# A change to a kernel

A Trainium2 kernel in raw Bass. Each change is traced through the code before it is run; then its result is given, and at the end why.

## The inputs

From the reference program:

~~~python
D_MODEL = 1024
BATCH = 1
SEQ = 1024
DEPTH = 2
DEC_BATCH = 8
DEC_SEQ = 1
PAST_LEN = 8192
PAGE_SIZE = 128
N_EVEN = (DEPTH + 1) // 2
N_ODD = DEPTH // 2
D_MIX = D_MODEL
D_HALF = D_MIX // 2
H_A = 4
DV_A = D_HALF // H_A
DK_A = DV_A // 2
GLA_RANK = 16
GLA_TAU = 16.0
H_B = 4
DV_B = D_HALF // H_B
DK_B = DV_B // 2
ROPE_BASE = 10000.0
H_C = 4
DK_C = D_HALF // H_C
DV_C = D_HALF // H_C
D_RG = D_HALF
RG_BLOCKS = 8
RG_BW = D_RG // RG_BLOCKS
RG_C = 8.0
CONV_W = 4
D_FF = (8 * D_MODEL + 3 * 256 - 1) // (3 * 256) * 256
CHUNK = 64
EPS = 1e-6
EVEN_SIZES = (H_A * DK_A, H_A * DK_A, H_A * DV_A, D_HALF, GLA_RANK,
              H_B * DK_B, H_B * DK_B, H_B * DV_B, D_HALF)
ODD_SIZES = (H_C * DK_C, H_C * DK_C, H_C * DV_C, H_C, H_C, H_C * DV_C, D_RG, D_RG)
D_IN_EVEN = sum(EVEN_SIZES)
D_IN_ODD = sum(ODD_SIZES)
kernel_name = "hybrid_gla_retnet_mlstm_rglru_step"
~~~

The reference program's inputs, by name, type and shape:

~~~text
x_prompt: float32 [1, 1024, 1024]
x_sample: float32 [8, 1, 1024]
state_gla: float32 [1, 8, 4, 64, 128]
state_ret: float32 [1, 8, 4, 64, 128]
state_mlstm_C: float32 [1, 8, 4, 128, 128]
state_mlstm_n: float32 [1, 8, 4, 128]
state_mlstm_m: float32 [1, 8, 4]
state_rglru_h: float32 [1, 8, 512]
state_rglru_conv: float32 [1, 8, 3, 512]
norm_mix: float32 [2, 1024]
norm_ffn: float32 [2, 1024]
norm_final: float32 [1024]
even_w_in: float32 [1, 1024, 3088]
even_w_lr: float32 [1, 16, 256]
even_b_lr: float32 [1, 256]
even_gn_gla: float32 [1, 512]
even_gn_ret: float32 [1, 512]
even_w_out: float32 [1, 1024, 1024]
odd_w_in: float32 [1, 1024, 3080]
ml_b_i: float32 [1, 4]
ml_b_f: float32 [1, 4]
odd_gn_ml: float32 [1, 512]
rg_conv_w: float32 [1, 4, 512]
rg_conv_b: float32 [1, 512]
rg_w_r: float32 [1, 8, 64, 64]
rg_b_r: float32 [1, 512]
rg_w_i: float32 [1, 8, 64, 64]
rg_b_i: float32 [1, 512]
rg_lam: float32 [1, 512]
odd_w_out: float32 [1, 1024, 1024]
ffn_w_up: float32 [2, 1024, 5632]
ffn_w_down: float32 [2, 2816, 1024]
~~~

## The kernel

This version passes the check below. Parts that the changes do not touch are left out, as marked.

~~~python
from contextlib import ExitStack
import numpy as np
import concourse.bass as bass
from concourse import mybir
F32 = mybir.dt.float32
F32R = mybir.dt.float32r
ALU = mybir.AluOpType
ACT = mybir.ActivationFunctionType
P = 128
D = 1024
KT = D // P
TP = 1024
NS = 8
NT = TP + NS
DFF = 2816
NF = DFF // P
NG = NF // 2
EPS = 1e-6
TAU = 16.0
HD = 128
DK = 64
# ... lines 22 to 25 left out
A, B = 0, 1
W = (512, 520)
C = 128
NC = 4
R0, R1, REF = 31, 95, 63
B_IN, B_OUT, B_FFN = 0, 24, 32
NB = B_FFN + 3 * NF
PC = {}
def _columns():
    at = 0
# ... lines 36 to 39 left out
        at += n
    return at
# ... lines 42 to 55 stand in the diff
                    add(("nrv", N_FFN[L, X]))
                add(("up", L, X, g, q))
                if q % 2:
                    add(("hh", L, X, g, q // 2))
                if q == 2:
                    add(("hl", L, X, g, 0))
                for s in at.get((g, q), ()):
# ... lines 63 to 71 stand in the diff
                        for s in at.get((g, 4), ()):
# ... lines 73 to 103 stand in the diff
            for ph in range(3):
                g, q = places[ph]
                at.setdefault((g + places[3][c], q), []).append((kind, X, c, ph))
        at.setdefault((places[0][0] + places[3][NC], places[0][1]), []).append((kind, X, NC, 0))
        return at
    def out(L, X, n, after):
        for m in range(KT):
            add(("out", L, X, m))
            if m:
                add(("xs", n, m - 1))
            for s in after.get(m, ()):
                add(s)
        add(("xs", n, KT - 1))
    def merge(*ds):
        at = {}
        for d in ds:
            for k, v in d.items():
                at.setdefault(k, []).extend(v)
        return at
    def mix(L, X):
        return [("mx", L, X, h) for h in range(8)]
# ... lines 125 to 166 left out
    at = {}
# ... lines 168 to 199 left out
        at = {}
# ... lines 201 to 207 left out
    def rows(X):
        return {(0, 0): [("r1", X, 0)], (0, 1): [("r1", X, 1)], (0, 2): [("r1", X, 2)], (1, 0): [("p1", X)]}
    projections(A, 4, recurrent(A))
    ffn(0, B, 5, merge(rows(A), scan("s1", A, ((0, 2), (0, 4), (1, 1), (1, 2, 4, 6, 8))),
                       {(9, 0): mix(1, A)[0:2], (9, 1): mix(1, A)[2:4], (9, 2): mix(1, A)[4:6], (9, 3): mix(1, A)[6:8]}))
    out(1, A, 6, {2: [("nrm", 5), ("nrv", 5)]})
# ... lines 214 to 227 stand in the diff
        it = order()
        self.u, self.bank, self.free, self.ev, self.evac = {}, {}, {}, {}, {}
        self.blocks, self.blk = [], {}
        used = [None] * 4
        count = {"D": 0, "A": 0}
        cur = 0
        n_units = 0
        src_first, src_end = [], []
        down = {}
        self.rs_end = {}
        rs_cur = {A: 0, B: 0}
        for x in it:
# ... lines 240 to 254 stand in the diff
            cur += nb
            self.u[x] = u
            self.bank[u] = b
            before = {"D": 0, "A": 0}
            for n in range(b, b + nb):
                if used[n] is not None:
                    e, c = self.ev[used[n]]
# ... lines 262 to 267 stand in the diff
            self.evac[x] = count[e]
            if k in ("sm", "in", "up"):
                rs_cur[X] = count[e]
            new = []
            if k == "sm":
                new = [("sm", x[1])]
            elif k == "in":
                new = [NB * x[1] + x[3]]
            elif k == "out":
                new = [NB * x[1] + B_OUT + x[3]]
# ... lines 278 to 292 stand in the diff
                    at = NB * x[1] + B_FFN + (8 + g * 6 if g < NG - 1 else 4 + (NG - 1) * 6)
                    new = [at, at + 1]
# ... lines 295 to 305 left out
        self.end = src_end
        self.n_units = n_units
        after = {}
# ... lines 309 to 318 left out
        assert sum(1 for x in out if x[0] == "w") == len(self.blocks)
    def done(self, x):
        return self.u[x] + 1
def build(nc, a, o):
    pl = Plan()
    ctx = ExitStack()
    with ctx:
        top = [nc.sbuf_base + (-nc.sbuf_base) % 64]
        def at(name, shape, dt, offset):
            return nc.alloc_sbuf_tensor_at(name, shape, dt, offset=offset, align_bytes=16)
# ... lines 329 to 335 left out
        U = KT * W[B] * 4
        RB = W[B] * 4
        rP, rQ, rSA, rSB = region(2 * U), region(2 * U), region(3 * U), region(3 * U)
        wreg = region(4 * 8192)
        wh = [at(f"wh{s}", [P, D], F32R, wreg + 8192 * s) for s in range(4)]
        wl = [at(f"wl{s}", [P, D], F32R, wreg + 8192 * s + 4096) for s in range(4)]
        wr = [at(f"wr{s}", [P, D], F32, wreg + 8192 * s + 4096) for s in range(4)]
        cc, par = sb("cc", NCC), sb("par", NPC)
        rs = [sb("rsA", W[A]), sb("rsB", W[B])]
# ... lines 345 to 347 left out
        S, Cn = at("S", [P, 512], F32, sreg), at("Cn", [P, 516], F32, sreg)
        mreg = region(4 * 180)
        kreg = region(4 * 40)
        xhA, xlA = at("xh0", [P, KT * W[A]], F32R, rP), at("xl0", [P, KT * W[A]], F32R, rP + U)
        xhB0, xlB0 = at("xh1", [P, KT * W[B]], F32R, rQ), at("xl1", [P, KT * W[B]], F32R, rQ + U)
# ... lines 353 to 358 stand in the diff
        hidh = at("hidh", [P, 4 * W[B]], F32R, rQ)
        hidl = at("hidl", [P, 4 * W[B]], F32R, rQ + 4 * RB)
        hf = at("hf", [P, 4 * W[B]], F32, rQ + 4 * RB)
# ... lines 362 to 364 left out
        for (L, X), b in sbase.items():
# ... lines 366 to 385 left out
        GS = tw("GS", 512, 27136)
# ... lines 387 to 392 left out
        vb = at("vb", [P, 8], F32, mreg + 688)
# ... lines 394 to 429 left out
        ps = ctx.enter_context(nc.psum_tensor("ps", [P, 8, 512], F32))
        def sem(name):
            return ctx.enter_context(nc.semaphore(name))
        s_w = [sem(f"w{s}") for s in range(4)]
        x_in = [sem(f"x_in{m}") for m in range(KT)]
        s_rsw = [sem(f"rsw{n}") for n in range(2)]
        s_prep = [sem(f"prep{X}") for X in (A, B)]
        s_ret = [sem(f"ret{X}") for X in (A, B)]
        s_rgc = [sem(f"rgc{X}") for X in (A, B)]
        (s_const, s_par, s_warm, s_smp, s_smp1, s_odd, s_st0, s_ss0, s_st1, s_ss1, s_rgo, s_y) = (sem(n) for n in (
# ... lines 440 to 445 stand in the diff
            "si", "sr", "hh", "hl", "ga", "mh", "ml", "fin"))
        (s_lf, s_ln, s_lg, s_fx, s_cos, s_rot, s_glr) = (sem(n) for n in ("lf", "ln", "lg", "fx", "cos", "rot", "glr"))
        (s_sc, s_tr, s_kt, s_o, s_kv, s_p, s_m, s_on, s_st, s_var, s_e, s_tok, s_std, s_qk, s_F) = (sem(n) for n in (
            "sc", "tr", "kt", "o", "kv", "p", "m", "on", "st", "var", "e", "tok", "std", "qk", "F"))
        (s_qt, s_pk, s_km, s_kvs, s_sf, s_sn, s_qo, s_q1, s_qm, s_q2, s_qm2, s_q3, s_q4, s_qx) = (sem(n) for n in (
            "qt", "pk", "km", "kvs", "sf", "sn", "qo", "q1", "qm", "q2", "qm2", "q3", "q4", "qx"))
        (s_ra, s_rb, s_rp, s_rc, s_re, s_pt, s_pa, s_pw) = (sem(n) for n in (
            "ra", "rb", "rp", "rc", "re", "pt", "pa", "pw"))
        (s_bc, s_ty, s_kt1, s_in, s_o1, s_ar, s_my, s_pp, s_y1, s_v1, s_d, s_tk1, s_it, s_s1) = (sem(n) for n in (
            "bc", "ty", "kt1", "in", "o1", "ar", "my", "pp", "y1", "v1", "d", "tk1", "it", "s1"))
        (s_xc, s_lam, s_lam2, s_th, s_rat, s_rsq, s_ru) = (sem(n) for n in ("xc", "lam", "lam2", "th", "rat", "rsq", "ru"))
# ... lines 457 to 465 stand in the diff
            return t[:, j * W[X]:(j + 1) * W[X]]
        def cut(ap, X):
            return ap if X == A else ap.rearrange("p (c w) -> p c w", c=2)
        def bank(b, X, first=0, end=P):
# ... lines 470 to 472 left out
        def heads(t, X, first, n, lo, hi, e=slice(0, P)):
# ... lines 474 to 481 left out
        def source_ready(eng, n, m):
            X = NORMS[n][0]
# ... lines 484 to 492 stand in the diff
            return 16 if L == 0 else 36
        def side_by_side(s):
# ... lines 495 to 503 left out
        def _(sp):
# ... lines 505 to 522 left out
            def transfer(name, m=None):
# ... lines 524 to 584 left out
                elif name == "smp1out":
                    sp.wait_ge(s_sn1, NS)
                    sp.dma_start(o["ss_odd"].rearrange("b p n -> p b n"),
# ... lines 588 to 593 stand in the diff
                    sp.wait_ge(s_unit, pl.done(("out", 0, A, KT - 1)))
                sp.wait_ge(s_evd, pl.evac["in", 0, X, j])
# ... lines 596 to 599 left out
            def final(m):
                sp.wait_ge(s_fin, m + 2)
                src = x[A][:].rearrange("p (m t) -> p m t", m=KT)
                sp.dma_start(o["yT"][:, m:m + 2, 0:W[A]], src[:, m:m + 2, :]).then_inc(s_y, 16)
            def final_half(c):
                src = x[B][:].rearrange("p (m t) -> p m t", m=KT)
                for m in range(0, KT, 2):
                    sp.wait_ge(s_fin, KT * (1 + c) + m + 2)
                    sp.dma_start(o["yT"][:, m:m + 2, 512 + 260 * c:772 + 260 * c],
                                 src[:, m:m + 2, 260 * c:260 * c + 260]).then_inc(s_y, 16)
            for k, *v in pl.items:
                if k == "w":
                    weights(v[0])
                elif k == "dma":
# ... lines 614 to 619 stand in the diff
                    final_half(v[0])
            sp.wait_ge(s_st0, 16)
            sp.wait_ge(s_ss0, 16)
            sp.wait_ge(s_st1, 32)
            sp.wait_ge(s_ss1, 48)
# ... lines 625 to 627 left out
        def _(pe):
            started = set()
            def banks_free(u):
                ge(pe, s_evd, pl.free[u]["D"])
                ge(pe, s_eva, pl.free[u]["A"])
            def weights_ready(u):
                for n in pl.blk[u]:
                    pe.wait_ge(s_hi, n + 1)
                    if n < 3:
                        pe.wait_ge(s_lod, n + 1)
                    else:
                        pe.wait_ge(s_lo, n - 2)
# ... lines 640 to 648 stand in the diff
                s, b = pl.blk[u][0] % 4, pl.bank[u]
                sh, sl = src
# ... lines 651 to 685 left out
            def on_x(u, X, n, cols):
                fresh = None
                if n not in started:
                    started.add(n)
                    fresh = lambda k: x_tile_ready(n, k)
                dense(u, X, cols, split_of(n), fresh)
            def on_mix(u, L, X):
# ... lines 693 to 728 stand in the diff
                pe.wait_ge(s_acce, 6)
                pe.matmul(ps[:, 6, 0:260], ones, rs[B][:, 0:260], start=True, stop=False)
# ... lines 731 to 926 left out
            for it in pl.items:
                k, *v = it
                u = pl.u.get(it)
                if it == ("sm", 0, A):
# ... lines 931 to 936 stand in the diff
                    norm_half_first()
                elif k == "nx":
# ... lines 939 to 983 left out
        def _(act):
            def weights_hi(n):
                w = block_cols(n)
                act.wait_ge(s_w[n % 4], 16 * (n // 4 + 1))
                raw, hi = wr[n % 4][:, 0:w], wh[n % 4][:, 0:w]
                if w == KT * 16:
                    raw, hi, _ = side_by_side(n % 4)
                act.activation(hi, raw, ACT.Copy).then_inc(s_hi, 1)
# ... lines 992 to 1002 stand in the diff
                ge(act, s_acc, KT * (n - 1) + m - 1)
                act.activation(sq[m % 2][:, 0:W[X]], src, ACT.Square).then_inc(s_sq, 1)
            def x_first(m):
                act.wait_ge(x_in[m], 16)
                act.activation(tile(xhA, m, A), tile(xraw[A], m, A), ACT.Copy, scale=pcol("gmix0", m)).then_inc(s_xh, 1)
# ... lines 1008 to 1010 left out
            def half_square(c, m):
# ... lines 1012 to 1014 left out
                act.wait_ge(s_evd, pl.evac["dh", c, B, m])
                if c and m > 5:
                    act.wait_ge(s_nrme, 1)
# ... lines 1018 to 1023 stand in the diff
                if c == 0:
                    act.activation(rs[B][:, e], ps[:, 6, 0:260], ACT.Sqrt, bias=pcol("eps"), scale=1.0 / D).then_inc(s_rse, 1)
# ... lines 1026 to 1083 left out
            def mix_hi(L, X, h):
# ... lines 1085 to 1094 left out
                dst, src = tile(mixh[L, X], h, X), tile(vm[L, X], h, X)
                if L == 0 or h < 4:
                    act.activation(dst, src, ACT.Copy, scale=pcol(f"gn{L}", h)).then_inc(s_mh, 1)
                else:
                    act.activation(dst, src, ACT.Copy).then_inc(s_mh, 1)
            def hidden_gate(it, X, q):
                act.wait_ge(s_evd, pl.evac[it])
# ... lines 1102 to 1108 stand in the diff
                if i == 0:
                    act.wait_ge(s_ra, X + 1)
                    act.activation(BB[X][0:4, 0:W[X]], BB[X][0:4, 0:W[X]], ACT.Exp, scale=-1.0)
                    act.drain()
                    act.activation(BB[X][0:4, 0:W[X]], BB[X][0:4, 0:W[X]], ACT.Ln, bias=1.0).then_inc(s_rb, 1)
                elif i == 2 and X == B:
                    act.wait_ge(s_rc, 2)
                    act.activation(rsm[0:4, :], rsm[0:4, :], ACT.Exp).then_inc(s_re, 1)
            def mlstm_columns(X):
                act.wait_ge(s_pt, X + 1)
                src = ps[:, 4, :].rearrange("p (c r) -> p c r", c=NC)
# ... lines 1120 to 1174 left out
            for it in pl.items:
                k, *v = it
                if k == "w":
                    weights_hi(v[0])
                elif k == "x0":
# ... lines 1180 to 1185 stand in the diff
                    norm_half(v[0])
                elif k == "xs":
# ... lines 1188 to 1225 left out
        def _(pool):
            def weights_lo(n):
# ... lines 1228 to 1232 left out
                if w == KT * 16:
                    raw, hi, lo = side_by_side(n % 4)
                pool.tensor_tensor(lo, raw, hi.bitcast(F32), ALU.subtract).then_inc(s_lo, 1)
            def x_squares(n, m):
# ... lines 1237 to 1240 left out
                if m == 0:
                    ge(pool, s_evd, pl.rs_end[n])
# ... lines 1243 to 1248 stand in the diff
                    return
# ... lines 1250 to 1256 stand in the diff
            def rotate(X, q):
                j = (2, 3, 6, 7)[q]
                pool.wait_ge(s_prep[X], 64)
                pool.wait_ge(s_evd, pl.evac["in", 0, X, j])
# ... lines 1261 to 1331 left out
            def rows(X):
                pool.wait_ge(s_ra, X + 1)
                pool.memset(RW[X][:], 0.0)
                pool.tensor_copy(h3(sel[X][0:4, :]), bcast(ident[0:4, 0:4], P))
                pool.memset(vt[X][:].rearrange("p (h n) -> p h n", h=4)[:, :, HD:HD + 1], 1.0)
                pool.drain()
                pool.sem_inc(s_rp, 1)
# ... lines 1339 to 1355 left out
            for k, *v in pl.items:
                if k == "w":
# ... lines 1358 to 1363 stand in the diff
                    rotate(*v)
                elif k == "s0i":
# ... lines 1366 to 1382 left out
        def _(v):
            def by_rs(it, dst, X, scale=None):
                u = pl.u[it]
                v.wait_ge(s_unit, u + 1)
                src = bank(pl.bank[u], X)
                if scale is None:
                    mm = v.tensor_tensor(cut(dst, X), src, cut(rs[X][:], X), ALU.mult)
                else:
                    mm = v.scalar_tensor_tensor(cut(dst, X), src, scale, cut(rs[X][:], X), ALU.mult, ALU.mult)
# ... lines 1392 to 1398 stand in the diff
                if n == 1:
# ... lines 1400 to 1405 stand in the diff
                raw, hi, lo = wr[n][:, 0:w], wh[n][:, 0:w], wl[n][:, 0:w]
                if w == KT * 16:
                    raw, hi, lo = side_by_side(n)
                v.tensor_tensor(lo, raw, hi.bitcast(F32), ALU.subtract).then_inc(s_lod, 1)
# ... lines 1410 to 1562 left out
            def gla_sample_end(i):
# ... lines 1564 to 1572 left out
                else:
# ... lines 1574 to 1578 left out
                    v.tensor_tensor(osb[:], osb[:], ors[:], ALU.mult)
                    v.drain()
# ... lines 1581 to 1588 stand in the diff
                else:
                    v.tensor_tensor(lo, src, hi, ALU.subtract).then_inc(s_ml, 1)
            def accumulate(it, L, X, m):
# ... lines 1592 to 1594 left out
                v.wait_ge(s_unit, u + 1)
                t = cut(tile(x[X], m, X), X)
                v.tensor_tensor(t, bank(pl.bank[u], X), t, ALU.add).then_inc(s_evd, 1)
            def up(it, L, X, g, q, n):
                if q % 2 == 0:
# ... lines 1600 to 1605 stand in the diff
                    v.wait_ge(s_sr, n)
                    v.wait_ge(s_unit, u + 1)
                    t = (2 * (g % 2) + q // 2) * W[X]
                    v.tensor_tensor(cut(hf[:, t:t + W[X]], X), bank(pl.bank[u], X), cut(sq[q // 2][:, 0:W[X]], X),
                                    ALU.mult).then_inc(s_evd, 1)
# ... lines 1611 to 1614 left out
            def rows(X, i):
# ... lines 1616 to 1875 left out
            for it in pl.items:
# ... lines 1877 to 1879 left out
                elif k == "x0":
# ... lines 1881 to 1886 stand in the diff
                    norm_half_first()
# ... lines 1888 to 1966 left out
    half = DK // 2
# ... lines 1968 to 1980 left out
    blocks, small = [], []
    for L in range(2):
# ... lines 1983 to 2000 left out
        up, dn = i["ffn_w_up"][L], i["ffn_w_down"][L]
# ... lines 2002 to 2015 left out
    for L in range(2):
# ... lines 2017 to 2081 left out
    return tuple(np.ascontiguousarray(x) for x in out)
~~~

## The check

Each version is built for the chip and then run in the instruction-level simulator with its race detector on. The run must end, and the outputs must be finite and agree with the reference within bounds. A version can fail by a data race, a semaphore race, a deadlock, NaN or inf, wrong values, a read of memory that it has not written, or a refusal by the build. The simulator fills memory that was never written with NaN and refuses most reads of bytes that still belong to an earlier tile. The race detector takes semaphore waits and drains, with what follows from them, as order. Queue order serves between TensorE's matmuls and transposes, except in the row-tile case below; on another engine it does not order a compute instruction's write after an earlier compute instruction's read, whatever the distance. It also counts as data races, when nothing orders them, two engines on one PSUM bank and 32-partition quadrant, reads included; two matmuls from different row tiles of one tiling mode into one bank and quadrant; and two Pool instructions in which different Q7 cores both read or both write the same 16 partitions, the cores being counted from each operand's start partition. A wait on an engine's compute instruction covers its earlier compute instructions. Most reads of SBUF or PSUM bytes last written under another tensor's name are refused, padding included.

## Change 1, to the kernel above

~~~diff
--- before.py
+++ after.py
@@ -42,14 +42,18 @@
 NPC = _columns()
 CC_ID, CC_ONE, CC_MASK, NCC = 0, 128, 256, 384
 NORMS = ((A, "gmix0"), (B, "gmix0"), (A, "gffn0"), (A, "gmix1"), (B, "gffn0"), (B, "gmix1"), (A, "gffn1"),
-         (A, None), (B, "gffn1"), (B, None))
+         (B, "gffn1"), (A, None), (B, None))
+LAST = 7
 IN1 = (12, 13, 14, 15, 20, 21, 22, 23, 0, 1, 2, 3, 4, 5, 6, 7, 8, 9, 10, 11, 16, 17, 18, 19)
 N_IN = {(0, A): 0, (0, B): 1, (1, A): 3, (1, B): 5}
-N_FFN = {(0, A): 2, (0, B): 4, (1, A): 6, (1, B): 8}
+N_FFN = {(0, A): 2, (0, B): 4, (1, A): 6, (1, B): 7}
+PIECE = (0, 1, 4, 5, 6, 7, 3)
+PSTEP = (0, 0, 1, 1, 2, 2, 3)
+PAIRS = ((0, 2), (4, 6), (6, 8), (3, 4))
 def order():
     it = []
     add = it.append
-    def ffn(L, X, n_next, at, halves=False):
+    def ffn(L, X, n_next, at):
         for g in range(NG):
             for q in range(4):
                 if g == 0 and q == 0 and (L, X) in ((0, A), (1, B)):
@@ -63,9 +67,13 @@
                     add(s)
                 if g == 0 and q == 0 and (L, X) in ((0, A), (1, B)):
                     add(("nrm", N_FFN[L, X]))
+            for s in at.get((g, "end"), ()):
+                add(s)
             if g:
                 for m in range(KT):
                     add(("down", L, X, g - 1, m))
+                    for s in at.get((g, "down", m), ()):
+                        add(s)
                     if m == 1:
                         add(("hl", L, X, g, 1))
                     if m == 3:
@@ -73,31 +81,55 @@
                             add(s)
             else:
                 add(("hl", L, X, g, 1))
-        if halves:
-            for c in range(2):
-                for m in range(KT):
-                    add(("dh", c, X, m))
-                    if m:
-                        add(("xe", c, m - 1))
-                    if c and m == 2:
-                        add(("ne", 0))
-                    if c and m == 4:
-                        add(("nr",))
-                    if c and m == 6:
-                        add(("nx", 4))
-                add(("xe", c, KT - 1))
-            add(("nx", 5))
-            add(("nx", 6))
-            add(("nx", 7))
-            add(("fe", 0))
-            add(("ne", 1))
-            add(("fe", 1))
-            return
         for m in range(KT):
             add(("down", L, X, NG - 1, m))
-            if m:
+            for s in at.get((NG, "down", m), ()):
+                add(s)
+            if m and n_next:
                 add(("xs", n_next, m - 1))
-        add(("xs", n_next, KT - 1))
+        if n_next:
+            add(("xs", n_next, KT - 1))
+    def last_ffn(at):
+        for f in range(NF):
+            g, kk = f // 2, f % 2
+            for i in range(7):
+                add(("sp", f, i))
+                if i == 1 and f and (kk or f == 2):
+                    add(("hl", 1, B, (f - 1) // 2, (f - 1) % 2))
+                for s in at.get((f, i), ()):
+                    add(s)
+            add(("hh", 1, B, g, kk))
+            if f + 2 < NF:
+                add(("wq", f + 2))
+            elif f + 2 == NF:
+                add(("wd", NG - 1))
+            if kk and g:
+                for m in range(KT):
+                    add(("down", 1, B, g - 1, m))
+                    if m == 1:
+                        add(("hl", 1, B, g, 1))
+                    for s in at.get((f, "down", m), ()):
+                        add(s)
+                if g + 1 < NG:
+                    add(("wd", g))
+        for c in range(2):
+            for m in range(KT):
+                add(("dh", c, B, m))
+                if m:
+                    add(("xe", c, m - 1))
+                if c and m == 2:
+                    add(("ne", 0))
+                if c and m == 4:
+                    add(("nr",))
+                if c and m == 6:
+                    add(("nx", 4))
+            add(("xe", c, KT - 1))
+        add(("nx", 5))
+        add(("nx", 6))
+        add(("nx", 7))
+        add(("fe", 0))
+        add(("ne", 1))
+        add(("fe", 1))
     def scan(kind, X, places):
         at = {}
         for c in range(NC):
@@ -214,14 +246,57 @@
     projections(B, 6, merge({1: [("dma", "rgB")]}, recurrent(B)))
     add(("dma", "oddB"))
     add(("dma", "rgout"))
-    ffn(1, A, 7, merge(rows(B), scan("s1", B, ((0, 2), (0, 4), (1, 0), (1, 2, 3, 4, 5))),
-                       {(6, 1): [("dma", "smp1")], (6, 2): [("u0",)], (7, 0): [("u1",)]},
-                       {p: [("us", 2 * i), ("us", 2 * i + 1)] for i, p in enumerate(((7, 2), (7, 4), (8, 1), (8, 3)))},
-                       {(8, 4): [("ue", 0), ("dma", "smp1out")], (9, 0): [("ue", 1)], (9, 2): mix(1, B)[0:2],
-                        (9, 3): mix(1, B)[2:4], (9, 4): mix(1, B)[4:6], (10, 0): mix(1, B)[6:8]}))
-    out(1, B, 8, {2: [("nrm", 7), ("nrv", 7)], 3: [("fin", 0), ("fin", 1)], 4: [("fo", 0), ("fin", 2), ("fin", 3)],
-                  5: [("fo", 2), ("fin", 4), ("fin", 5)], 6: [("fo", 4), ("fin", 6), ("fin", 7)], 7: [("fo", 6)]})
-    ffn(1, B, 9, {}, halves=True)
+    outs = []
+    for m in range(KT):
+        outs.append(("out", 1, B, m))
+        if m:
+            outs.append(("xs", LAST, m - 1))
+    outs += [("xs", LAST, KT - 1), ("wd", 0), ("lnw",)]
+    ffn(1, A, None, merge(rows(B), scan("s1", B, ((0, 2), (0, 4), (1, 0), (1, 2, 3, 4, 5))),
+                          {(6, 1): [("dma", "smp1")], (6, 2): [("u0",)], (7, 0): [("u1",)]},
+                          {p: [("us", 2 * i), ("us", 2 * i + 1)] for i, p in enumerate(((7, 2), (7, 4), (8, 1), (8, 3)))},
+                          {(8, 2): mix(1, B)[4:6], (8, 4): [("ue", 0), ("dma", "smp1out")], (9, 0): [("ue", 1)] + mix(1, B)[6:8],
+                           (9, 1): mix(1, B)[0:2], (9, 2): mix(1, B)[2:4], (9, "end"): outs,
+                           (9, "down", 2): [("nrm", LAST)], (9, "down", 3): [("nrv", LAST)],
+                           (9, "down", 6): [("xn", 0)], (9, "down", 7): [("xn", 1)],
+                           (10, 0): [("xn", 2), ("xn", 3), ("xh", 0)], (10, 1): [("xn", 4), ("xn", 5)],
+                           (10, 2): [("xn", 6), ("xn", 7), ("xh", 1)], (10, 3): [("xt", 0), ("xt", 1)], (10, "end"): [("wq", 0)],
+                           (10, "down", 1): [("xh", 3), ("xh", 2)], (10, "down", 3): [("xt", 2), ("xl", 0)],
+                           (10, "down", 4): [("xh", 4), ("xl", 1)], (10, "down", 5): [("xh", 5), ("wS", 0)],
+                           (10, "down", 6): [("wH", 0, 0), ("xl", 2), ("xh", 6)],
+                           (10, "down", 7): [("wq", 1), ("wH", 0, 1), ("xl", 3)], (NG, "down", 0): [("wH", 0, 2), ("xl", 4)],
+                           (NG, "down", 1): [("wH", 0, 3), ("xl", 5)], (NG, "down", 2): [("xl", 6)],
+                           (NG, "down", 5): [("wS", 1)]}))
+    at = {(0, i): [("wH", 1, i - 1)] for i in (1, 2, 3, 4)}
+    for f in range(2, NF):
+        if f == 2 or f % 2 == 0:
+            at.setdefault((f - 1, 3), []).append(("wS", f))
+            for j, i in enumerate((4, 5, 6)):
+                at.setdefault((f - 1, i), []).append(("wH", f, j))
+            at.setdefault((f, 0) if f == 2 else (f - 1, "down", 0), []).append(("wH", f, 3))
+        elif f == 3:
+            at.setdefault((2, 3), []).append(("wS", f))
+            for j, i in enumerate((4, 5, 6)):
+                at.setdefault((2, i), []).append(("wH", f, j))
+            at.setdefault((3, 0), []).append(("wH", f, 3))
+        else:
+            at.setdefault((f - 2, "down", 3), []).append(("wS", f))
+            for j, m in enumerate((4, 5, 6, 7)):
+                at.setdefault((f - 2, "down", m), []).append(("wH", f, j))
+    at.setdefault((0, 5), []).append(("wD", 0, 0))
+    at.setdefault((0, 6), []).append(("wD", 0, 1))
+    for g in range(1, NG):
+        f = 2 * g + 2 if g + 1 < NG else 2 * g + 1
+        at.setdefault((f, 3), []).append(("wD", g, 0))
+        at.setdefault((f, 5), []).append(("wD", g, 1))
+    for m in range(KT):
+        at.setdefault((4 + m, 2), []).append(("xs", 8, m))
+    at.setdefault((12, 4), []).extend([("nrm", 8), ("nrv", 8)])
+    for m in range(0, KT, 2):
+        at.setdefault((14 + m // 2, 1), []).append(("fin", m))
+        at.setdefault((14 + m // 2, 4), []).append(("fin", m + 1))
+        at.setdefault((14 + m // 2, 6), []).append(("fo", m))
+    last_ffn(at)
     return it
 class Plan:
     def __init__(self):
@@ -240,15 +315,14 @@
             k = x[0]
             if k == "xs" and x[2] == 0:
                 self.rs_end[x[1]] = rs_cur[NORMS[x[1]][0]]
-            if k not in ("sm", "in", "z", "out", "up", "down", "dh", "rg", "s1"):
+            if k not in ("sm", "in", "z", "out", "up", "down", "dh", "rg", "s1", "sp"):
                 continue
             if k == "s1" and not (x[3] == 2):
                 continue
             u = n_units
             n_units += 1
-            X = {"sm": 2, "in": 2, "z": 1, "out": 2, "up": 2, "down": 2, "dh": 2, "rg": 1, "s1": 1}[k]
-            X = x[X]
-            nb = 1 if k == "dh" else 2 if X == B or k == "s1" else 1
+            X = B if k == "sp" else x[{"sm": 2, "in": 2, "z": 1, "out": 2, "up": 2, "down": 2, "dh": 2, "rg": 1, "s1": 1}[k]]
+            nb = 1 if k in ("dh", "sp") else 2 if X == B or k == "s1" else 1
             if nb == 2 and cur % 2:
                 cur += 1
             b = cur % 4
@@ -262,6 +336,17 @@
                     before[e] = max(before[e], c)
                 used[n] = u
             self.free[u] = before
+            if k == "sp":
+                i = x[2]
+                if i == 0:
+                    count["A"] += 1
+                    self.ev[u] = ("A", count["A"])
+                else:
+                    self.ev[u] = ("D", count["D"] + (0, 1, 2, 5, 3, 4, 6)[i])
+                    if i == 6:
+                        count["D"] += 6
+                self.evac[x] = self.ev[u][1]
+                continue
             e = "A" if k == "rg" else "D"
             count[e] += 1
             self.ev[u] = (e, count[e])
@@ -278,15 +363,8 @@
             elif k == "up":
                 g, q = x[3], x[4]
                 new = [NB * x[1] + B_FFN + (0 if g == 0 else 4 + (g - 1) * 6) + q]
-            elif k == "dh":
-                g = NG - 1
-                if x[1:] == (0, B, 0):
-                    new = [NB + B_FFN + 4 + g * 6, NB + B_FFN + 5 + g * 6]
-                    down["dh"] = [len(self.blocks), len(self.blocks) + 1]
-                else:
-                    for n in down["dh"]:
-                        src_end[n] = u
-                    self.blk[u] = down["dh"]
+            elif k == "dh" or k == "down" and x[1:3] == (1, B):
+                continue
             elif k == "down":
                 g = x[3]
                 if x[4] == 0:
@@ -353,6 +431,30 @@
         xhB, xlB = at("xh2", [P, KT * W[B]], F32R, rSA + U), at("xl2", [P, KT * W[B]], F32R, rSA + 2 * U)
         xraw = [at("xr0", [P, KT * W[A]], F32, rSB), at("xr1", [P, KT * W[B]], F32, rQ + U)]
         x = [at("xA", [P, KT * W[A]], F32, rQ + U), at("xB", [P, KT * W[B]], F32, rSA)]
+        Q = W[B] // 2
+        qat = [rSA + U + 4 * KT // 2 * Q * n for n in range(8)] + [rSB + 2 * U + 4 * KT // 2 * Q * n for n in range(4)]
+        qat += [rSB + 4 * KT // 2 * Q * n for n in range(2)]
+        xq = at("xq", [P, 4 * KT // 2 * Q], F32, qat[0])
+        lo_at = (qat[0], qat[2], qat[4], qat[1], qat[3], qat[5], qat[6])
+        hi_at = tuple(qat[7:14])
+        xqr = [xq[:, n * KT // 2 * Q:(n + 1) * KT // 2 * Q] if n < 4 else at(f"xqr{i}", [P, KT // 2 * Q], F32, lo_at[i])[:]
+               for i, n in enumerate((0, 2, 4, 1, 3, 5, 6))]
+        xql = [at(f"xql{i}", [P, KT // 2 * Q], F32R, lo_at[i]) for i in range(7)]
+        xqh = [at(f"xqh{i}", [P, KT // 2 * Q], F32R, hi_at[i]) for i in range(7)]
+        wset = ((rP, rP + 16384), (wreg + 16384, wreg))
+        wqr = [at(f"wqr{s}", [P, 4096], F32, wset[s][0]) for s in range(2)]
+        wql = [at(f"wql{s}", [P, 4096], F32R, wset[s][0]) for s in range(2)]
+        wqh = [at(f"wqh{s}", [P, 4096], F32R, wset[s][1]) for s in range(2)]
+        dbase = rSB + 2 * 4 * KT // 2 * Q
+        dat = (dbase, dbase + 8192, rP, rP + 8192)
+        dwh = [at(f"dwh{s}", [P, D], F32R, dat[s]) for s in range(4)]
+        dwl = [at(f"dwl{s}", [P, D], F32R, dat[s] + 4096) for s in range(4)]
+        dwr = [at(f"dwr{s}", [P, D], F32, dat[s] + 4096) for s in range(4)]
+        def dslot(g, i, t):
+            return t[i if g < NG - 1 else 2 + i]
+        gsum = at("gsum", [P, W[B]], F32, dbase + 16384)
+        p1, usum = at("p1", [P, Q], F32, dbase + 16384 + RB), at("usum", [P, Q], F32, dbase + 16384 + RB + 4 * Q)
+        assert dbase + 16384 + 2 * RB <= rSB + 2 * U
         def split_of(n):
             X = NORMS[n][0]
             return (xhA, xlA) if X == A else (xhB0, xlB0) if n == 1 else (xhB, xlB)
@@ -440,6 +542,10 @@
             "const", "par", "warm", "smp", "smp1_in", "odd", "st0", "ss0", "st1", "ss1", "rgo", "yout"))
         (s_hi, s_lo, s_unit, s_evd, s_eva, s_xh, s_xl, s_sq, s_acc, s_nrm, s_nq) = (sem(n) for n in (
             "whi", "wlo", "unit", "evd", "eva", "xh", "xl", "sq", "acc", "nrm", "nq"))
+        s_wq = [sem(f"wq{s}") for s in range(2)]
+        s_wd = [sem(f"wd{s}") for s in range(4)]
+        (s_wsum, s_qhi, s_qlo, s_dhi, s_dlo, s_xn, s_xqh, s_xql, s_gsi, s_hm) = (sem(n) for n in (
+            "wsum", "qhi", "qlo", "dhi", "dlo", "xn", "xqh", "xql", "gsi", "hm"))
         (s_lod, s_sq0, s_acc0, s_sqe, s_acce, s_nrme, s_rse) = (sem(n) for n in (
             "wlod", "sq0", "acc0", "sqe", "acce", "nrme", "rse"))
         (s_si, s_sr, s_hh, s_hl, s_ga, s_mh, s_ml, s_fin) = (sem(n) for n in (
@@ -457,9 +563,13 @@
         (s_u1, s_u2, s_u3, s_u4, s_u5, s_u6, s_u7, s_u8, s_uo, s_pk1, s_km1, s_kv1, s_sf1, s_sn1, s_ux) = (sem(n) for n in (
             "u1", "u2", "u3", "u4", "u5", "u6", "u7", "u8", "uo", "pk1", "km1", "kv1", "sf1", "sn1", "ux"))
         ident, ones, mask = (cc[:, n:n + 128] for n in (CC_ID, CC_ONE, CC_MASK))
-        XI = {0: 0, 1: 1, 2: 2, 3: 3, 4: 4, 5: 5, 6: 6, 8: 7}
+        XI = {0: 0, 1: 1, 2: 2, 3: 3, 4: 4, 5: 5, 6: 6}
+        XH = (0, 1, 3, 2, 4, 5, 6)
+        XQ = tuple(XH.index(i) for i in range(7))
         FI = {(0, A): 0, (0, B): 1, (1, A): 2, (1, B): 3}
         MI = {(0, A): 0, (0, B): 8, (1, A): 16, (1, B): 24}
+        def mixed(L, X, h):
+            return MI[L, X] + ((h + 4) % 8 if (L, X) == (1, B) else h) + 1
         def pcol(name, j=0, p=P):
             return par[0:p, PC[name] + j:PC[name] + j + 1]
         def tile(t, j, X):
@@ -484,9 +594,8 @@
             if n < 2:
                 eng.wait_ge(x_in[m], 16 * (n + 1))
                 return tile(xraw[X], m, X)
-            unit = {2: ("out", 0, A, m), 4: ("out", 0, B, m), 6: ("out", 1, A, m), 8: ("out", 1, B, m),
-                    3: ("down", 0, A, NG - 1, m), 5: ("down", 0, B, NG - 1, m), 7: ("down", 1, A, NG - 1, m),
-                    9: ("down", 1, B, NG - 1, m)}[n]
+            unit = {2: ("out", 0, A, m), 4: ("out", 0, B, m), 6: ("out", 1, A, m), 7: ("out", 1, B, m),
+                    3: ("down", 0, A, NG - 1, m), 5: ("down", 0, B, NG - 1, m), 8: ("down", 1, A, NG - 1, m)}[n]
             eng.wait_ge(s_evd, pl.evac[unit])
             return tile(x[X], m, X)
         def small_cols(L):
@@ -588,6 +697,26 @@
                                  Cs[:].rearrange("p (b n) -> p b n", b=NS)).then_inc(s_ss1, 16)
                     sp.dma_start(o["n_s"], nin[:]).then_inc(s_ss1, 16)
                     sp.dma_start(o["m_all"], ms[0:4, 0:9]).then_inc(s_ss1, 16)
+            def weight_set(f):
+                if f == 0:
+                    sp.wait_ge(s_unit, pl.done(("up", 1, A, NG - 1, 3)))
+                elif f == 1:
+                    sp.wait_ge(s_unit, pl.done(("down", 1, A, NG - 2, KT - 1)))
+                else:
+                    sp.wait_ge(s_unit, pl.done(("sp", f - 2, 6)))
+                b = NB + B_FFN + (2 * f if f < 2 else 4 + (f // 2 - 1) * 6 + 2 * (f % 2))
+                for i in range(2):
+                    sp.dma_start(wqr[f % 2][:, i * D:(i + 1) * D], a["wblk"][b + i]).then_inc(s_wq[f % 2], 16)
+            def down_blocks(g):
+                if g == 0:
+                    sp.wait_ge(s_unit, pl.done(("out", 1, B, KT - 1)))
+                elif g < NG - 1:
+                    sp.wait_ge(s_unit, pl.done(("down", 1, B, g - 1, KT - 1)))
+                else:
+                    sp.wait_ge(s_unit, pl.done(("sp", NF - 2, 6)))
+                b = NB + B_FFN + (8 + g * 6 if g < NG - 1 else 4 + (NG - 1) * 6)
+                for i in range(2):
+                    sp.dma_start(dslot(g, i, dwr)[:], a["wblk"][b + i]).then_inc(dslot(g, i, s_wd), 16)
             def swapped(X, q):
                 j = (2, 3, 6, 7)[q]
                 if X == B:
@@ -614,6 +743,10 @@
                     transfer(*v)
                 elif k == "rs":
                     swapped(*v)
+                elif k == "wq":
+                    weight_set(v[0])
+                elif k == "wd":
+                    down_blocks(v[0])
                 elif k == "fo":
                     final(v[0])
                 elif k == "fe":
@@ -640,9 +773,9 @@
             def x_tile_ready(n, k):
                 pe.wait_ge(s_xh, KT * XI[n] + k + 1)
                 pe.wait_ge(s_xl, KT * XI[n] + k + 1)
-            def mix_tile_ready(n, k):
-                pe.wait_ge(s_mh, n + k + 1)
-                pe.wait_ge(s_ml, n + k + 1)
+            def mix_tile_ready(L, X, k):
+                pe.wait_ge(s_mh, mixed(L, X, k))
+                pe.wait_ge(s_ml, mixed(L, X, k))
             def dense(u, X, cols, src, ready):
                 weights_ready(u)
                 banks_free(u)
@@ -693,36 +826,61 @@
                 fresh = None
                 if (L, X) not in started:
                     started.add((L, X))
-                    fresh = lambda k: mix_tile_ready(MI[L, X], k)
+                    fresh = lambda k: mix_tile_ready(L, X, k)
                 dense(u, X, P, (mixh[L, X], mixl[L, X]), fresh)
+            def product(u, f, i):
+                pe.wait_ge(s_qhi, 4 * f + PSTEP[i] + 1)
+                pe.wait_ge(s_qlo, 4 * f + PSTEP[i] + 1)
+                if f == 0:
+                    pe.wait_ge(s_xqh, XQ[i] + 1)
+                    pe.wait_ge(s_xql, i + 1)
+                banks_free(u)
+                b = pl.bank[u]
+                for k in range(KT // 2):
+                    w, e = slice(PIECE[i] * 512 + k * P, PIECE[i] * 512 + (k + 1) * P), slice(k * Q, (k + 1) * Q)
+                    for wt, xt, first, end in ((wqh[f % 2], xqh[i], k == 0, False), (wqh[f % 2], xql[i], False, False),
+                                               (wql[f % 2], xqh[i], False, k == KT // 2 - 1)):
+                        mm = pe.matmul(ps[:, b, 0:Q], wt[:, w], xt[:, e], start=first, stop=end)
+                mm.then_inc(s_unit, 1)
+            def down_weights(u, L, X, g, k):
+                if (L, X) == (1, B):
+                    return dslot(g, k, dwh), dslot(g, k, dwl)
+                s = pl.blk[u][k] % 4
+                return wh[s], wl[s]
+            def down_ready(u, L, X, g):
+                if (L, X) == (1, B):
+                    pe.wait_ge(s_dhi, 2 * g + 2)
+                    pe.wait_ge(s_dlo, 2 * g + 2)
+                else:
+                    weights_ready(u)
+                pe.wait_ge(s_hh, FI[L, X] * NF + 2 * g + 2)
+                pe.wait_ge(s_hl, FI[L, X] * NF + 2 * g + 2)
             def down(u, L, X, g, m):
                 if m == 0:
-                    weights_ready(u)
-                    pe.wait_ge(s_hh, FI[L, X] * NF + 2 * g + 2)
-                    pe.wait_ge(s_hl, FI[L, X] * NF + 2 * g + 2)
+                    down_ready(u, L, X, g)
                 banks_free(u)
                 b = pl.bank[u]
                 for k in range(2):
-                    s, w = pl.blk[u][k] % 4, slice(m * P, (m + 1) * P)
+                    hi, lo_ = down_weights(u, L, X, g, k)
+                    w = slice(m * P, (m + 1) * P)
                     t = (2 * (g % 2) + k) * W[X]
-                    for wt, xt, first, end in ((wh[s], hidh, k == 0, False), (wh[s], hidl, False, False),
-                                               (wl[s], hidh, False, k == 1)):
+                    for wt, xt, first, end in ((hi, hidh, k == 0, False), (hi, hidl, False, False),
+                                               (lo_, hidh, False, k == 1)):
                         for c, lo, n in pieces(X):
                             mm = pe.matmul(ps[:, b + c, 0:n], wt[:, w], xt[:, t + lo:t + lo + n], start=first, stop=end)
                 mm.then_inc(s_unit, 1)
             def down_half(u, c, m):
                 g = NG - 1
                 if (c, m) == (0, 0):
-                    weights_ready(u)
-                    pe.wait_ge(s_hh, FI[1, B] * NF + 2 * g + 2)
-                    pe.wait_ge(s_hl, FI[1, B] * NF + 2 * g + 2)
+                    down_ready(u, 1, B, g)
                 banks_free(u)
                 b = pl.bank[u]
                 for k in range(2):
-                    s, w = pl.blk[u][k] % 4, slice(m * P, (m + 1) * P)
+                    hi, lo_ = down_weights(u, 1, B, g, k)
+                    w = slice(m * P, (m + 1) * P)
                     t = (2 * (g % 2) + k) * W[B] + 260 * c
-                    for wt, xt, first, end in ((wh[s], hidh, k == 0, False), (wh[s], hidl, False, False),
-                                               (wl[s], hidh, False, k == 1)):
+                    for wt, xt, first, end in ((hi, hidh, k == 0, False), (hi, hidl, False, False),
+                                               (lo_, hidh, False, k == 1)):
                         mm = pe.matmul(ps[:, b, 0:260], wt[:, w], xt[:, t:t + 260], start=first, stop=end)
                 mm.then_inc(s_unit, 1)
             def norm_half_first():
@@ -931,6 +1089,8 @@
                     first_units(u)
                 elif it == ("in", 0, A, 0):
                     pass
+                elif k == "sp":
+                    product(u, *v)
                 elif k == "dh":
                     down_half(u, v[0], v[2])
                 elif it == ("ne", 0):
@@ -992,11 +1152,9 @@
             def x_split(n, m):
                 X, g = NORMS[n]
                 src = source_ready(act, n, m)
-                if g:
+                if g and n != LAST:
                     if n == 4:
                         act.wait_ge(s_ss0, 16)
-                    if n == 8:
-                        act.wait_ge(s_ss1, 48)
                     act.activation(tile(split_of(n)[0], m, X), src, ACT.Copy, scale=pcol(g, m)).then_inc(s_xh, 1)
                 if n == 1:
                     act.wait_ge(s_acc0, KT)
@@ -1018,6 +1176,29 @@
                 elif m > 1:
                     act.wait_ge(s_acce, 6 * c + m - 1)
                 act.activation(half_of(c, m), tile(x[B], m, B)[:, e], ACT.Square).then_inc(s_sqe, 1)
+            def quarter_hi(i):
+                act.wait_ge(s_xn, (1, 2, 4, 3, 2, 3, 5)[i])
+                act.activation(xqh[i][:], xqr[i], ACT.Copy).then_inc(s_xqh, 1)
+            def set_hi(f, j):
+                if j in (0, 3):
+                    act.wait_ge(s_wq[f % 2], 32 * (f // 2 + 1))
+                else:
+                    act.wait_ge(s_wsum, f + 1)
+                if (f, j) == (1, 0):
+                    act.wait_ge(s_unit, pl.done(("down", 1, A, NG - 1, KT - 1)))
+                e = slice(512 * PAIRS[j][0], 512 * PAIRS[j][1])
+                act.activation(wqh[f % 2][:, e], wqr[f % 2][:, e], ACT.Copy).then_inc(s_qhi, 1)
+            def down_hi(g, k):
+                act.wait_ge(dslot(g, k, s_wd), 16 * (g + 1) if g < NG - 1 else 16)
+                act.activation(dslot(g, k, dwh)[:], dslot(g, k, dwr)[:], ACT.Copy).then_inc(s_dhi, 1)
+            def first_product(it, f, i):
+                act.wait_ge(s_unit, pl.u[it] + 1)
+                if f:
+                    act.wait_ge(s_evd, pl.evac["sp", f - 1, 4])
+                act.activation(p1[:], ps[:, pl.bank[pl.u[it]], 0:Q], ACT.Copy).then_inc(s_eva, 1)
+            def gate_sum(f):
+                act.wait_ge(s_evd, pl.evac["sp", f, 4])
+                act.activation(gsum[:], gsum[:], ACT.Silu).then_inc(s_gsi, 1)
             def norm_half(c):
                 e = slice(260 * c, 260 * c + 260)
                 act.wait_ge(s_nrme, c + 1)
@@ -1102,7 +1283,10 @@
                 t = sq[q // 2][:, 0:W[X]]
                 act.activation(t, t, ACT.Silu).then_inc(s_si, 1)
             def hidden_hi(L, X, g, k):
-                act.wait_ge(s_evd, pl.evac["up", L, X, g, 2 * k + 1])
+                if (L, X) == (1, B):
+                    act.wait_ge(s_hm, 2 * g + k + 1)
+                else:
+                    act.wait_ge(s_evd, pl.evac["up", L, X, g, 2 * k + 1])
                 t = slice((2 * (g % 2) + k) * W[X], (2 * (g % 2) + k + 1) * W[X])
                 act.activation(hidh[:, t], hf[:, t], ACT.Copy).then_inc(s_hh, 1)
             def rows(X, i):
@@ -1180,6 +1364,18 @@
                     x_first(v[0])
                 elif k == "q0x":
                     x_first_square(v[0])
+                elif k == "lnw":
+                    act.activation(vb[:, 0:1], pcol("eps"), ACT.Ln)
+                elif k == "xh":
+                    quarter_hi(v[0])
+                elif k == "wH":
+                    set_hi(*v)
+                elif k == "wD":
+                    down_hi(*v)
+                elif k == "sp" and v[1] == 0:
+                    first_product(it, *v)
+                elif k == "sp" and v[1] == 4:
+                    gate_sum(v[0])
                 elif k == "xe":
                     half_square(*v)
                 elif k == "ne":
@@ -1243,6 +1439,19 @@
                     pool.tensor_copy(rs[X][:], t).then_inc(s_acc, 1)
                 else:
                     pool.tensor_tensor(rs[X][:], rs[X][:], t, ALU.add).then_inc(s_acc, 1)
+            def set_lo(f, j):
+                pool.wait_ge(s_qhi, 4 * f + j + 1)
+                pool.wait_ge(s_wsum, f + 1)
+                for n in range(*PAIRS[j]):
+                    e = slice(512 * n, 512 * n + 512)
+                    last = pool.tensor_tensor(wql[f % 2][:, e], wqr[f % 2][:, e], wqh[f % 2][:, e].bitcast(F32), ALU.subtract)
+                last.then_inc(s_qlo, 1)
+            def down_lo(g, k):
+                pool.wait_ge(s_dhi, 2 * g + k + 1)
+                hi, lo, raw = (dslot(g, k, t) for t in (dwh, dwl, dwr))
+                for e in (slice(0, 512), slice(512, 1024)):
+                    last = pool.tensor_tensor(lo[:, e], raw[:, e], hi[:, e].bitcast(F32), ALU.subtract)
+                last.then_inc(s_dlo, 1)
             def half_squares(c, m):
                 e = slice(260 * c, 260 * c + 260)
                 if m > (3 if c else 5):
@@ -1250,7 +1459,7 @@
                 pool.drain()
                 pool.wait_ge(s_sqe, KT * c + m + 1)
                 if m == 0:
-                    pool.wait_ge(s_evd, pl.evac["up", 1, B, NG - 1, 2])
+                    pool.wait_ge(s_xn, 2)
                     pool.tensor_copy(rs[B][:, e], half_of(c, 0)).then_inc(s_acce, 1)
                 else:
                     pool.tensor_tensor(rs[B][:, e], rs[B][:, e], half_of(c, m), ALU.add).then_inc(s_acce, 1)
@@ -1358,6 +1567,10 @@
                     weights_lo(v[0])
                 elif k == "xs":
                     x_squares(*v)
+                elif k == "wH":
+                    set_lo(*v)
+                elif k == "wD":
+                    down_lo(*v)
                 elif k == "xe":
                     half_squares(*v)
                 elif k == "rot":
@@ -1392,7 +1605,7 @@
                 mm.then_inc(s_evd, 1)
             def x_split(n, m):
                 X, g = NORMS[n]
-                if not g:
+                if not g or n == LAST:
                     return
                 src = source_ready(v, n, m)
                 v.wait_ge(s_xh, KT * XI[n] + m + 1)
@@ -1400,6 +1613,65 @@
                     v.wait_ge(s_sq, m + 1)
                 v.scalar_tensor_tensor(tile(split_of(n)[1], m, X), src, pcol(g, m),
                                        tile(split_of(n)[0], m, X).bitcast(F32), ALU.mult, ALU.subtract).then_inc(s_xl, 1)
+            def scaled(m):
+                kh, k = m // 4, m % 4
+                half = KT // 2 * Q
+                dst = xq[:, 2 * half * kh:2 * half * (kh + 1)].rearrange("p (t c) -> p t c", t=2)[:, :, k * Q:(k + 1) * Q]
+                mm = v.scalar_tensor_tensor(dst, cut(tile(x[B], m, B), B), pcol("gffn1", m), cut(rs[B][:], B), ALU.mult, ALU.mult)
+                if k == 3:
+                    mm.then_inc(s_xn, 1)
+            def quarter_sum(i):
+                v.drain()
+                b11, b12, b21, b22 = xqr[0], xqr[3], xqr[1], xqr[4]
+                if i == 0:
+                    v.tensor_tensor(xqr[5], b22, b12, ALU.subtract)
+                    v.drain()
+                    v.tensor_tensor(b12, b12, b11, ALU.subtract).then_inc(s_xn, 1)
+                elif i == 1:
+                    v.tensor_tensor(xqr[2], b22, xqr[3], ALU.subtract).then_inc(s_xn, 1)
+                else:
+                    v.tensor_tensor(xqr[6], xqr[2], b21, ALU.subtract).then_inc(s_xn, 1)
+            def quarter_lo(i):
+                v.drain()
+                v.wait_ge(s_xqh, XQ[i] + 1)
+                v.tensor_tensor(xql[i][:], xqr[i], xqh[i][:].bitcast(F32), ALU.subtract).then_inc(s_xql, 1)
+            def set_sums(f):
+                a11, a12, a21, a22, s2, s1, s4, s3 = (wqr[f % 2][:, 512 * n:512 * n + 512] for n in range(8))
+                v.drain()
+                v.wait_ge(s_wq[f % 2], 32 * (f // 2 + 1))
+                v.tensor_tensor(s1, a21, a22, ALU.add)
+                v.tensor_tensor(s3, a11, a21, ALU.subtract)
+                v.drain()
+                v.tensor_tensor(s2, s1, a11, ALU.subtract)
+                v.drain()
+                v.tensor_tensor(s4, a12, s2, ALU.subtract).then_inc(s_wsum, 1)
+            def products_sum(it, f, i):
+                if i == 0:
+                    return
+                u = pl.u[it]
+                src = ps[:, pl.bank[u], 0:Q]
+                t = (2 * (f // 2 % 2) + f % 2) * W[B]
+                v.drain()
+                if i == 1:
+                    v.wait_ge(s_eva, pl.evac["sp", f, 0])
+                v.wait_ge(s_unit, u + 1)
+                if i == 1:
+                    v.tensor_tensor(gsum[:, 0:Q], src, p1[:], ALU.add).then_inc(s_evd, 1)
+                elif i == 2:
+                    v.tensor_tensor(usum[:], src, p1[:], ALU.add).then_inc(s_evd, 1)
+                elif i == 3:
+                    v.tensor_tensor(p1[:], src, usum[:], ALU.add)
+                elif i == 4:
+                    v.tensor_tensor(gsum[:, Q:2 * Q], src, p1[:], ALU.add).then_inc(s_evd, 1)
+                elif i == 5:
+                    v.tensor_tensor(usum[:], src, usum[:], ALU.add).then_inc(s_evd, 1)
+                    v.drain()
+                    v.tensor_tensor(hf[:, t + Q:t + 2 * Q], ps[:, pl.bank[pl.u["sp", f, 3]], 0:Q], usum[:], ALU.add).then_inc(s_evd, 1)
+                else:
+                    v.tensor_tensor(hf[:, t:t + Q], usum[:], src, ALU.subtract).then_inc(s_evd, 1)
+                    v.drain()
+                    v.wait_ge(s_gsi, f + 1)
+                    v.tensor_tensor(hf[:, t:t + 2 * Q], hf[:, t:t + 2 * Q], gsum[:], ALU.mult).then_inc(s_hm, 1)
             def weights_lo(n):
                 w = block_cols(n)
                 v.wait_ge(s_hi, n + 1)
@@ -1581,8 +1853,7 @@
                     v.tensor_tensor(heads(vm[0, B], B, 0, 8, 512, 520), osb[:].rearrange("p (b h) -> p h b", b=NS),
                                     heads(gt[0, B], B, 0, 8, 512, 520), ALU.mult).then_inc(s_qx, 1)
             def mix_lo(L, X, h):
-                n = MI[L, X] + h + 1
-                v.wait_ge(s_mh, n)
+                v.wait_ge(s_mh, mixed(L, X, h))
                 src, hi, lo = tile(vm[L, X], h, X), tile(mixh[L, X], h, X).bitcast(F32), tile(mixl[L, X], h, X)
                 if L == 0 or h < 4:
                     v.scalar_tensor_tensor(lo, src, pcol(f"gn{L}", h), hi, ALU.mult, ALU.subtract).then_inc(s_ml, 1)
@@ -1600,6 +1871,8 @@
                     v.drain()
                     if (L, X, g, q) == (1, A, 0, 0):
                         v.wait_ge(s_rgo, 64)
+                    if (L, X, g, q) == (1, A, NG - 1, 0):
+                        v.wait_ge(s_acc, KT * LAST)
                     by_rs(it, sq[q // 2][:, 0:W[X]], X)
                 else:
                     u = pl.u[it]
@@ -1881,6 +2154,16 @@
                     x_first(z[0])
                 elif k == "q0x":
                     x_first_square(z[0])
+                elif k == "xn":
+                    scaled(z[0])
+                elif k == "xt":
+                    quarter_sum(z[0])
+                elif k == "xl":
+                    quarter_lo(z[0])
+                elif k == "wS":
+                    set_sums(z[0])
+                elif k == "sp":
+                    products_sum(it, *z)
                 elif k == "dh":
                     accumulate_half(it, z[0], z[2])
                 elif k == "nr":
~~~

### Trace

1. Hunks in order.
   - `NORMS`, `LAST = 7`, `PIECE`, `PSTEP`, `PAIRS`: B's `gffn1` norm becomes 7, the last A norm 8.
   - `ffn`, `last_ffn`: FFN (1,B) becomes seven half-size products `sp` per f.
   - `order` tail: `out(1,B)` moves inside `ffn(1,A)` at (9,"end"); `mix(1,B)` runs h=4..7 before h=0..3.
   - `Plan`: `sp` takes one bank; events D+1..D+6 and one A per f.
   - SBUF names: `xq`, `xql`, `xqh`, `wqr/wql/wqh`, `dwr/dwh/dwl`, `gsum`, `p1`, `usum` over rSA, rSB, rP and wreg.
   - Semaphores: `wq`, `wd`, `wsum`, `qhi`, `qlo`, `dhi`, `dlo`, `xn`, `xqh`, `xql`, `gsi`, `hm`; `XI` loses 8.
   - SP: `weight_set`, `down_blocks`. PE: `product`, new down sources.
   - Act: `x_split` loses `act.wait_ge(s_ss1, 48)`; new hi copies, `first_product`, `gate_sum`, `lnw`.
   - Pool: `set_lo`, `down_lo`, `s_xn` in place of an `up` event. DVE: `scaled`, sums, `products_sum`, a wait at up (1,A,10,0).

2. Algebra. `scaled` puts k-half kh and token half t in quarter 2kh+t, so xqr[0],[3],[1],[4] are B11,B12,B21,B22. `quarter_sum` gives T3=B22-B12, T1=B12-B11, T2=B22-T1, T4=T2-B21. `set_sums` gives S1=A21+A22, S3=A11-A21, S2=S1-A11, S4=A12-S2. With PIECE the products are A11B11, A12B21, S2T2, S1T1, S4B22, S3T3, A22T4. The sums form C11=P1+P2, U2, U4, C12=U4+P3, U3, C22=U3+P5, C21=U3-P4. That is Winograd's form; the gate row is `gsum`, the up row is `hf`. Values are right.

3. Bytes. Q=260, one quarter is 4160, U=16640. Eight quarters fill rSA+U..rSA+3U exactly (33280); four fill rSB+2U..3U; two fill rSB..rSB+8320. The down slots end at rSB+24704, then `gsum`, `p1` and `usum` end at 28864, under 33280. wset 0 takes 32768 of rP's 33280. No overflow.

4. Names. `xql[i]` replaces `xqr[i]`. Can it destroy a quarter that a sum still needs? `("xl", 0)` follows `("xt", 2)`, the last sum, and `quarter_lo` waits for `s_xqh`. The xh order 0,1,3,2,4,5,6 matches `XQ`; its `s_xn` waits 1,2,3,4,2,3,5 match increments at m=3, m=7, xt0, xt1, xt2. Closed.

5. Banks. For one f the DVE increments are: i=1 one, i=2 one, i=3 none, i=4 one, i=5 two, i=6 one. The tuple `(0, 1, 2, 5, 3, 4, 6)` gives i=3 event 5, the read of P5's bank in the second i=5 add. Four units later the next unit, `sp(f+1,0)` or the first `down` where a down loop comes between, reuses that bank behind event 5. `p1` for f+1 waits for event 3 of f, its last DVE read. i=6 brings the count to six. Closed.

6. Weight sets. wq 0 waits for the last `up` on xhA; wq 1 for down (1,A,9,7); f>=2 for `sp(f-2,6)`. At f=5: `wq` 5 is added at f=3 after `hh`, `wS` 5 after down m=3, `wH` 5 at m=4..7, the last two after wS/wH 4. At f=21 they fall in iteration 19, before iteration 20. `s_qhi` reaches 4f+1..4f+4 in order, and `set_lo` waits for `s_wsum` before overwriting raw pieces. f=1's hi half at wreg waits for the last down of (1,A). No cycle appears.

7. Down blocks. wD 0 is at f=0; for g=1 to 9 wD g at f=2g+2 precedes down g at f=2g+3; wD 10 is at f=21 in rP after `sp(20,6)`, the last reader of set 0. `s_wd` wants 16(g+1) for g<10 and 16 for g=10. `hl` of f=0,1 comes at f=1,2; of 2 at f=3; of 3 in f=3's downs; the last, 21, in f=21's downs. Closed.

8. sq and rs. `out(1,B)` squares use sq before up (1,A,10,0); `s_acc` counts from norm 1, so `KT * LAST` = 56 covers norm 7. The half squares reuse sq after norm 8; the DVE passes norm 8's result for `fin` before any `dh` event, which orders the Pool reads. `rs[B]` rewritten in halves waits for `s_xn` 2, after all `scaled` reads. `scaled` has no drain of its own; the DVE `accumulate` of downs 4 to 6 lies between `nrv` and it, but its opening lines are left out.

9. `mixed` for (1,B): h=4 is rank 1, h=0 is rank 5, matching the item order. Conditions on h inside `mix_hi` are left out.

10. The removed wait. The old code read `if n == 8: act.wait_ge(s_ss1, 48)` right before the Act write into `split_of(8)[0]`, which is `xh2` at rSA+U. The matching DVE write into `xl2` at rSA+2U waited for `s_xh`, so it stood behind that wait too. `s_ss1` counts three DMAs of `smp1out`, which read `Cs`, `nin` and `ms`. `Cs` viewed as `"p (b n) -> p b n"` with b=8 is a large state array (4 heads of 128 for 8 samples would be 16384 bytes, just within U). Its address is left out, but a wait before writes to rSA+U..3U says that a read source lies there. The twin `if n == 4: act.wait_ge(s_ss0, 16)` stays for the same buffer.

11. Who writes those bytes now? `("xn", 0)` at (9,"down",6): `scaled` has the DVE write `xq` at rSA+U, up to rSA+2U over m=0..7; `xqr[2]`, `[5]`, `[6]` and `xqh[0]` fill the rest up to rSA+3U. So the whole old xh2/xl2 span is rewritten. Does anything order these after the `smp1out` DMAs issued at (8,4)? `scaled` has no wait at all. What comes shortly before it on the DVE is `nrv`, on `s_nq`, and `accumulate`, on `s_unit`. PE's units depend on `s_mh`, `s_ml`, `s_hh` and the weights. Those give `s_sn1`-side order at most, meaning the DVE finished producing, not that the DMA finished reading.

12. Could SP carry it? SP issues `smp1out` before `wd` 0, yet the Trainium skill's DMA page says that completion is not FIFO per issuing engine and that only the full semaphore count shows completion. `s_wd` and `s_wq` cover their own transfers; whether they cover `smp1out` too is left open. The printed waits on `s_ss1` are SP's at the kernel's end. The deleted line was on Act, and no new line replaces it.

13. Other unordered touches: `lnw` writes `vb[:, 0:1]`, whose readers are left out, so nothing is decided there.

14. Weighing. Algebra, counts, banks and slot reuse hold. The riskiest access is the DVE write of `xq` over rSA+U while the `smp1out` DMA may still read `Cs`; the only printed protection of that region was removed. Real timing might leave enough distance, but the detector wants a semaphore. The forecast is a data race there, with doubt because the address of `Cs` is unseen.

Verdict before the run: it fails with a data race (chance of passing: 38 in 100).

### Result

The version passed the check. It also gave the right result on a Trainium2 chip.

## Why change 1 passed

A near version failed with a data race:

~~~text
RaceCondition: Single-core race (core 0)
READ(wqh0_101) without proper synchronization with prior op WRITE(wqh0_101) which is Activation instruction #971, but this READ is only synchronized with Activation instructions through #970.
Prior Instruction I-20131 : ACT Activation wait:S[wq0]>=96 out=[dt.float32r@wqh0_101_set+1536:[[4096, 128], [1, 512]]] in=[dt.float32@wqr0_97_set+1536:[[4096, 128], [1, 512]], 0, 1, 0] func=ActivationFunctionType.Copy  update:S[qhi]++1
[cut]
~~~

From that version to this one (the hunks that bear on the fault; 9 others are left out):

~~~diff
--- before.py
+++ after.py
@@ -272,5 +274,5 @@
             for j, i in enumerate((4, 5, 6)):
                 at.setdefault((f - 1, i), []).append(("wH", f, j))
-            at.setdefault((f, 0), []).append(("wH", f, 3))
+            at.setdefault((f, 0) if f == 2 else (f - 1, "down", 0), []).append(("wH", f, 3))
         elif f == 3:
             at.setdefault((2, 3), []).append(("wS", f))
~~~

The easiest place to break was the shared count `s_qhi`. The PE waits with `pe.wait_ge(s_qhi, 4 * f + PSTEP[i] + 1)`, so the Act queue must finish all four `wH` of f before the first of f+1.

The set for f=5 is placed at `(f - 2, "down", m)`, that is, iteration 3, m=4 to 7. In the near version the last piece of f=4 stood at `(f, 0)`, that is (4,0), after them. Count 20, which `sp(4,6)` awaits, was then reached by `wH(5,0)`: 16 for f=0 to 3, 19 after three pieces of f=4, then 20.

The message fits. `S[wq0]>=96` gives f=4, and offset 1536 with 512 elements is `PAIRS[3]`. The reader is not named; it is likely `sp(4,6)`, whose `PIECE` is 3. Act #970 is likely `first_product` of f=4, known to the PE through `s_eva`.

`at.setdefault((f, 0) if f == 2 else (f - 1, "down", 0), [])` puts the last piece at down m=0, before m=4. f=2 keeps (2,0) because iteration 1 has no down loop, and f=3 comes later still. The deciding rule comes from the code and the message: a count of one engine's compute increments is reached by those that come first on its queue, whichever set they belong to, and a wait for it does not cover a piece that comes later.

The trace in hindsight. Steps 10 and 14 went beyond what the printed lines support, and in step 11 "Those give `s_sn1`-side order at most" goes past the printed lines, since `mix_hi` and other waits are left out; what step 12 says of the printed `s_ss1` waits holds. Step 10 says of the removed `act.wait_ge(s_ss1, 48)` that "a wait before writes to rSA+U..3U says that a read source lies there". A wait shows that an order was once kept, not that `Cs`, `nin` or `ms` share those bytes. Step 10 had itself noted that no address supported this, yet step 14 ranked the inference as the fault. The printed lines supported an open question at most. The run reported no race there; it does not say whether the bytes are disjoint or another order holds.

Step 6 had the right place: it found that the f=5 pieces come after those of f=4 and that `s_qhi` counts in order. It did not name this as the riskiest point or say why f=2 is an exception. Setting `(f - 1, "down", 0)` beside `(f - 2, "down", m)` for the next f shows that margin before the run.

The recounted bytes, bank events and `s_xn` values in steps 3 to 5 hold.

To carry over. When a change schedules pieces of alternating buffer sets under one counting semaphore, list the producer's queue order across neighbouring sets and compare it with each awaited count. A deleted wait alone does not prove that two buffers overlap.
